# A change to a kernel

A Trainium2 kernel in Tile. Each change is traced through the code before it is run; then its result is given, and at the end why.

## The inputs

From the reference program:

~~~python
D_MODEL = 1024
BATCH = 1
SEQ = 256
DEPTH = 2
EPS = 1e-6
HEAD_DIM = 64
ATTN_PATTERNS = ((128, 1), (512, 4), (2048, 16))
N_ATTN_GROUPS = 3
HEADS_PER_GROUP = 8
N_ATTN_HEADS = N_ATTN_GROUPS * HEADS_PER_GROUP
ATTN_WIDTH = N_ATTN_HEADS * HEAD_DIM
ATTN_OUT_WIDTH = HEADS_PER_GROUP * HEAD_DIM
ROPE_THETA = 10000.0
SSD_WIDTH = 2 * D_MODEL
SSD_HEAD_DIM = 64
SSD_HEADS = SSD_WIDTH // SSD_HEAD_DIM
SSD_GROUPS = 8
SSD_HEADS_PER_GROUP = SSD_HEADS // SSD_GROUPS
SSD_STATE = 128
SSD_CHUNK = 128
SSD_CONV = 4
SSD_XBC_WIDTH = SSD_WIDTH + 2 * SSD_GROUPS * SSD_STATE
LRU_BLOCKS = 16
LRU_BLOCK_WIDTH = 80
LRU_WIDTH = LRU_BLOCKS * LRU_BLOCK_WIDTH
LRU_CONV = 4
LRU_C = 8.0
N_BRANCHES = 3
IN_SPLITS = (ATTN_WIDTH, ATTN_WIDTH, ATTN_WIDTH, SSD_WIDTH, SSD_XBC_WIDTH, SSD_HEADS,
             LRU_WIDTH, LRU_WIDTH, N_BRANCHES * D_MODEL)
IN_COLS = sum(IN_SPLITS)
MOE_GROUPS = 4
EXPERTS_PER_GROUP = 8
N_EXPERTS = MOE_GROUPS * EXPERTS_PER_GROUP
TOP_K = 2
~~~

## The kernel

This version passes the check below. Parts that the changes do not touch are left out, as marked.

~~~python
import math
from collections import deque
from contextlib import ExitStack, nullcontext
import numpy as np
import concourse.bass as bass
import concourse.tile as tile
from concourse import mybir
F32 = mybir.dt.float32
F32R = mybir.dt.float32r
I32 = mybir.dt.int32
AF = mybir.ActivationFunctionType
OP = mybir.AluOpType
AX = mybir.AxisListType
DEPTH = 2
EPS = 1e-6
NEG = -1e30
CAP = 64
N_PAGES, N_HALF = 42, 11
DENSE, BRANCH, OUT, MOE = (4, 8), (99, 9), (99, 4), (99, 0)
IF_AT, MOE_IF, MOE_CLAIM, MOE_LAST = 8, 6, 7, 3
LEAD, OUT_LEAD = 4, 3
Q0, K0, V0, Z0, X0, DT0, LG0, LX0, MG0 = 0, 1536, 3072, 4608, 6656, 10752, 10784, 12064, 13344
def _chunks():
    ch = []
    def put(kind, i, c0, n=512):
        ch.append((kind, i, [(c0, c0 + n)]))
    b0, c0 = X0 + 2048, X0 + 3072
    for s in range(2):
        put("B", s, b0 + 512 * s)
        put("C", s, c0 + 512 * s)
        put("X", 2 * s, X0 + 1024 * s)
        put("X", 2 * s + 1, X0 + 1024 * s + 512)
        for i in (2 * s, 2 * s + 1):
# ... lines 34 to 36 left out
    for hp in range(4):
        for kind, base in (("q", Q0), ("k", K0)):
            ch.append((kind, hp, [(base + (8 * g + 2 * hp + j) * 64 + 32 * e, base + (8 * g + 2 * hp + j) * 64 + 32 * e + 32)
                                  for e in range(2) for g in range(3) for j in range(2)]))
    for n in range(2):
        put("m", (n, 1), MG0 + 1024 + 512 * n)
    put("lx", 0, LX0)
    put("lx", 1, LX0 + 512)
    ch.append(("lxg", 0, [(LX0 + 1024, LX0 + 1280), (LG0, LG0 + 256)]))
    put("lg", 0, LG0 + 256)
    put("lg", 1, LG0 + 768)
# ... lines 48 to 51 left out
CHUNKS = _chunks()
CHUNK_W = [sum(hi - lo for lo, hi in pieces) for _, _, pieces in CHUNKS]
CHUNK_AT = [1024 * sum(CHUNK_W[:i]) for i in range(len(CHUNKS) + 1)]
def _straddles(i):
    return 0 < i < 10 and (128 * i) % 80 != 0
LRU_B = [0]
for _i in range(10):
    LRU_B.append(LRU_B[-1] + (4 if _straddles(_i) else 2))
_COLS = {}
_nc = 0
# ... lines 62 to 65 left out
NCOL = _nc
MODC = _COLS["cw"][0]
_CONST = {}
def _consts():
    i = np.arange(128)
    parts = []
    def put(name, a):
        off = sum(p.shape[1] for p in parts)
        _CONST[name] = (off, off + a.shape[1])
        parts.append(np.ascontiguousarray(a, dtype=np.float32))
    le = (i[:, None] <= i[None, :]).astype(np.float32)
    put("ident", np.eye(128))
# ... lines 78 to 88 left out
    for dil, win in ((1, 128), (4, 512), (16, 2048)):
        d = 128 + i[:, None] - np.arange(256)[None, :]
        masks.append(np.where((d >= 0) & (d <= win) & (d % dil == 0), 0.0, NEG))
    put("mask", np.concatenate(masks, axis=1))
    return np.concatenate(parts, axis=1)
CONSTS = _consts()
EARLY = _CONST["mask"][0]
def bc(ap, shape):
    return ap.to_broadcast(shape)
class Pages:
    def __init__(self, pool, n):
        self.pool, self.n, self.live, self.on_free = pool, n, 0, None
    def get(self, shape, dtype, name):
        assert self.live < self.n, name
        self.live += 1
        return self.pool.tile(shape, dtype, name=name, tag="page")
    def free(self, n=1):
        self.live -= n
        if self.on_free:
            self.on_free()
class Ring:
    def __init__(self, nc, pages, loads):
        self.nc, self.pages, self.loads = nc, pages, deque(loads)
        self.ready = deque()
        self.reserve = 0
        self.ahead = 8
        pages.on_free = self.pump
        self.on = False
    def start(self):
        self.on = True
        self.pump()
    def pump(self):
        while self.on and self.loads and len(self.ready) < self.ahead and self.pages.live < self.pages.n - self.reserve:
            self.issue()
    def issue(self):
        shape, src = self.loads.popleft()
        t = self.pages.get(shape, F32, "w")
        self.last = self.nc.sync.dma_start(t, src).ins
        self.ready.append(t)
    def take(self):
        if not self.ready:
            self.issue()
        t = self.ready.popleft()
        self.pump()
        return t
class Side:
    def __init__(self):
        self.clock, self.threads = 0, []
    def add(self, gen):
        self.threads.append([self.clock, gen])
    def tick(self, most=3):
        self.clock += 1
        n = 0
        for t in list(self.threads):
            if n >= most:
                break
            if t[0] <= self.clock:
                n += 1
                try:
                    t[0] = self.clock + next(t[1])
                except StopIteration:
                    self.threads.remove(t)
    def drain(self, keep=0):
        while len(self.threads) > keep:
            self.tick(99)
def trunk(tc, a, out):
    nc = tc.nc
    ctx = ExitStack()
    with ctx:
        cpool = ctx.enter_context(tc.tile_pool(name="const", bufs=1))
        small = ctx.enter_context(tc.tile_pool(name="small", bufs=1))
        ppool = ctx.enter_context(tc.tile_pool(name="pages", bufs=N_PAGES))
        psum = ctx.enter_context(tc.tile_pool(name="ps", bufs=1, space=bass.MemoryType.PSUM))
        Trunk(tc, nc, a, out, cpool, small, ppool, psum).run()
class Trunk:
    def __init__(self, tc, nc, a, out, cpool, small, ppool, psum):
        self.tc, self.nc, self.a, self.out = tc, nc, a, out
        self.cpool, self.small, self.psum = cpool, small, psum
        self.pages = Pages(ppool, N_PAGES)
        self.side = Side()
        self.table_op = None
    def const(self, name):
        lo, hi = _CONST[name]
        return self.cn[:, lo:hi]
    def col(self, l, name):
        lo, hi = _COLS[name]
        if lo < MODC:
            return self.modc[:, l, lo:hi]
        assert l == self.cols_of
        return self.cols[:, lo - MODC:hi - MODC]
    def k(self, shape, name, bufs=2, dtype=F32):
        return self.small.tile(shape, dtype, name=name, tag=name, bufs=bufs)
    def half(self, shape, name, dtype=F32):
        return self.small.tile(shape, dtype, name=name, tag="half", bufs=N_HALF)
    def warm(self, f, after):
        t = self.k([128, 1], "warm", 1)
        self.act(t, after, f, scale=0.0)
    def pm(self):
        t = self.psum.tile([128, 512], F32, name="pm", tag="pm", bufs=4)
        return t
    def ps(self):
        t = self.psum.tile([128, 512], F32, name="pside", tag="pside", bufs=4)
        return t
    def after(self, ins):
        return self.tc.issue_after(ins) if ins else nullcontext()
    def mm(self, o, l, r, start=True, stop=True):
        return self.nc.tensor.matmul(o, l, r, start=start, stop=stop, skip_group_check=True)
    def mm3(self, o, lh, ll, rh, rl, start, stop):
        self.mm(o, lh, rh, start, False)
        self.mm(o, lh, rl, False, False)
        self.mm(o, ll, rh, False, stop)
    def tr(self, o, i):
        self.nc.tensor.transpose(o, i, self.ident)
    def act(self, o, i, f, chain=False, **kw):
        if not chain and f in (AF.Copy, AF.Identity, AF.Square):
            self.nc.scalar.activation(out=o, in_=i, func=f, **kw)
            return
        with self.after(self.table_op):
            self.table_op = self.nc.scalar.activation(out=o, in_=i, func=f, **kw).ins
    def copy(self, o, i):
        self.nc.scalar.activation(out=o, in_=i, func=AF.Copy)
    def tt(self, o, x, y, op):
        self.nc.vector.tensor_tensor(out=o, in0=x, in1=y, op=op)
    def ts(self, o, x, s1, op0, s2=None, op1=None):
        if op1 is None:
            self.nc.vector.tensor_scalar(o, x, s1, None, op0=op0)
        else:
            self.nc.vector.tensor_scalar(o, x, s1, s2, op0=op0, op1=op1)
    def stt(self, o, x, s, y, op0, op1):
        self.nc.vector.scalar_tensor_tensor(out=o, in0=x, scalar=s, in1=y, op0=op0, op1=op1)
    def rmax(self, o, x):
        self.nc.vector.tensor_reduce(out=o, in_=x, axis=AX.X, op=OP.max)
    def rsum(self, o, x):
        self.nc.vector.tensor_reduce(out=o, in_=x, axis=AX.X, op=OP.add)
    def split_act(self, hi, lo, src):
        self.copy(hi, src)
        self.tt(lo, src, hi.bitcast(F32), OP.subtract)
    def run(self):
        nc, a = self.nc, self.a
        self.cn = self.cpool.tile([128, CONSTS.shape[1]], F32, name="cn")
        self.modc = self.cpool.tile([128, DEPTH, MODC], F32, name="modc")
        self.x = [self.pages.get([128, 1024], F32, f"x{b}") for b in range(2)]
        cT = self.cpool.tile([128, 8], F32, name="cT")
        pos = self.cpool.tile([128, 2], I32, name="pos")
        nc.scalar.dma_start(cT, a["c"])
        for b in range(2):
            nc.scalar.dma_start(self.x[b], a["x"][b * 128:(b + 1) * 128])
        nc.scalar.dma_start(self.modc, a["modc"])
        nc.scalar.dma_start(self.cn[:, 0:EARLY], a["consts"][:, 0:EARLY])
        nc.gpsimd.dma_start(pos, a["positions"])
        self.load_cols(0)
        self.ident = self.const("ident")
        self.eps = self.cpool.tile([128, 1], F32, name="eps")
        nc.vector.memset(self.eps, EPS)
        self.ler = self.cpool.tile([128, 128], F32R, name="ler")
        self.oner = self.cpool.tile([128, 1], F32R, name="oner")
        self.gtr = self.cpool.tile([128, 128], F32R, name="gtr")
        self.acol = [self.cpool.tile([128, 32], F32, name=f"acol{l}") for l in range(DEPTH)]
        ca = self.k([128, 8], "ca", 1)
        self.act(ca, cT, AF.Silu)
        self.c32 = self.cpool.tile([128, 8, 32], F32, name="c32")
        self.ca = ca
        jobs = self.jobs = [self.layer_jobs(l) for l in range(DEPTH)]
        loads = []
        for l in range(DEPTH):
            for phase in jobs[l]:
                loads += [j.loads[q] for j, q in phase if q is not None]
            loads += self.expert_loads(l)
        self.ring = Ring(nc, self.pages, loads)
        self.dense_claim()
        self.ring.reserve, self.ring.ahead = 6, 99
        self.ring.start()
        with self.after(self.ring.last):
            nc.sync.dma_start(self.cn[:, EARLY:], a["consts"][:, EARLY:])
        self.pos_in = pos
        for l in range(DEPTH):
            self.layer(l, jobs[l])
        self.final()
    def load_cols(self, l):
        self.cols = self.k([128, NCOL - MODC], "cols", 1)
        self.rows = self.k([128, 100], "rows", 1)
        self.nc.gpsimd.dma_start(self.cols, self.a["cols"][l])
        self.nc.gpsimd.dma_start(self.rows, self.a["rows"][l])
        self.cols_of = l
    def rope_tables(self, pos):
# ... lines 274 to 276 left out
        self.cos = self.cpool.tile([128, 2, 32], F32, name="cos")
        self.sin = self.cpool.tile([128, 2, 32], F32, name="sin")
        self.nsin = self.cpool.tile([128, 2, 32], F32, name="nsin")
        t = self.half([128, 2, 2, 32], "ang")
        ang, kk = t[:, 0], t[:, 1]
        for b in range(2):
# ... lines 283 to 289 left out
        for c in (c1, c2, c3):
            self.stt(ang, kk, -c, ang, OP.mult, OP.add)
        self.ts(ang, ang, math.pi - 1e-6, OP.min, -(math.pi - 1e-6), OP.max)
        self.act(self.sin, ang, AF.Sin)
        self.stt(kk, ang, -1.0, ang, OP.mult, OP.max)
        self.ts(kk, kk, -1.0, OP.mult, math.pi / 2, OP.add)
        self.act(self.cos, kk, AF.Sin)
        self.ts(self.nsin, self.sin, -1.0, OP.mult)
    def ada_job(self, l, n, kind, i):
        return Job(self, "ada", [([128, 2, 512], self.a["ada_w"][l, n, q]) for q in range(4)], (l, n, kind, i))
    def gate_page(self, l, i):
        g = self.gate[l, i] = self.pages.get([128, 1024], F32, "gate")
        src = self.a["ada_b"][l:l + 1, (2 + 3 * i) * 1024:(3 + 3 * i) * 1024]
        self.nc.gpsimd.dma_start(g, bass.AP(tensor=src.tensor, offset=src.offset, ap=[[0, 128], [1, 1024]]))
    def spread(self, p, row, start=True):
        self.mm(p, self.const("le")[0:1], row, start, True)
    def ada_finish(self, job):
        l, n, kind, i = job.arg
        co = self.half([128, 512], "cond")
        p = job.banks[0] if kind == "c" and l == self.l == 0 and i < 16 else self.ps()
        if kind == "g":
            self.copy(co, job.banks[0])
            if i % 2 == 0:
                self.gate_page(l, i // 2)
            g = self.gate[l, i // 2]
            o = g[:, (i % 2) * 512:(i % 2) * 512 + 512]
            self.mm(p, bc(self.const("sel"), [128, 128]), co)
# ... lines 317 to 328 left out
    def rstd(self, o, ss, n):
        self.act(o, ss, AF.Sqrt, scale=1.0 / n, bias=self.eps)
        self.nc.vector.reciprocal(o, o)
    def square(self, b, n, ss, junk):
        self.act(junk, self.x[b][:, 512 * n:512 * n + 512], AF.Square, accum_out=ss[:, n:n + 1])
        if n == 0:
            self.ts(ss[:, 0:1], ss[:, 0:1], 1.0 / 1024, OP.mult, EPS, OP.add)
    def rms(self, ss):
        r = self.k([128, 1], "rs", 4)
        self.act(r, ss[:, 1:2], AF.Sqrt, scale=1.0 / 1024, bias=ss[:, 0:1])
        self.nc.vector.reciprocal(r, r)
        return r
    def norm(self, b, junk):
        ss = self.k([128, 2], "ss", 4)
        for n in range(2):
            self.square(b, n, ss, junk[:, 512 * n:512 * n + 512])
        return self.rms(ss)
    def dense_claim(self):
        self.hT, self.hh, self.hl = [[self.pages.get([128, 4, 256], d, n) for h in range(2)]
                                     for n, d in (("hT", F32), ("hh", F32R), ("hl", F32R))]
    def dense_norm(self, l):
        self.dg = []
        for b in range(2):
            d = self.half([128, 128], "dg")
            self.ts(d, self.ident, self.norm(b, self.hh[b].rearrange("p k t -> p (k t)")), OP.mult)
            self.dg.append(d)
    def dense_x(self, h):
        for kp in (2 * h, 2 * h + 1):
            p = self.ps().rearrange("p (k t) -> p k t", k=2)
            for k in range(2):
                kc = 2 * kp + k
                for b in range(2):
                    self.mm(p[:, k, b * 128:(b + 1) * 128], self.x[b][:, kc * 128:(kc + 1) * 128], self.dg[b])
            self.dense_xT[kp] = p
    def dense_T(self, l, h):
        for i in range(2):
            s = slice(2 * i, 2 * i + 2)
            self.modulate(l, 0, 2 * h + i, self.dense_xT[2 * h + i])
            self.split_act(self.hh[h][:, s], self.hl[h][:, s], self.hT[h][:, s])
            self.prepare_to(2 * h + i + 1 if l else i + 1)
        self.pages.free()
    def modulate(self, l, which, kp, p):
        gs = self.acol[l][:, 16 * which:16 * which + 8]
        sh = self.acol[l][:, 16 * which + 8:16 * which + 16]
        for k in range(2):
            kc = 2 * kp + k
            o = self.hT[kc // 4][:, kc % 4]
            if k:
                self.act(o, p[:, k], AF.Identity, scale=gs[:, kc:kc + 1], bias=sh[:, kc:kc + 1])
            else:
                self.ts(o, p[:, k], gs[:, kc:kc + 1], OP.mult, sh[:, kc:kc + 1], OP.add)
    def x_T(self, kp, xn):
        p = self.ps().rearrange("p (k t) -> p k t", k=2)
        for k in range(2):
            kc = 2 * kp + k
            for b in range(2):
                self.tr(p[:, k, b * 128:(b + 1) * 128], xn[b][:, kc * 128:(kc + 1) * 128])
        return p
    def router_start(self, l):
        gs, sh = self.acol[l][:, 16:24], self.acol[l][:, 24:32]
        wr = self.k([128, 8, 36], "wr", 1)
        self.nc.gpsimd.dma_start(wr, self.a["w_router"][l])
        yield 1
        p = self.ps()
        for kc in range(8):
            self.mm(p[:, 0:36], bc(sh[:, kc:kc + 1], [128, 128]), wr[:, kc], kc == 0, kc == 7)
        self.rbias = self.k([128, 36], "rbias", 1)
        self.tt(self.rbias, p[:, 0:36], self.rows[:, 64:100], OP.add)
        self.tt(wr, wr, bc(gs[:, :, None], [128, 8, 36]), OP.mult)
        self.wr = wr
    def logits(self, n):
        if n == 0:
            self.lbank = self.pm()
        for kp in (2 * n, 2 * n + 1):
            p = self.x_T(kp, self.x)
            o = self.half([128, 2, 256], "xT")
            self.copy(o[:, 0], p[:, 0])
            self.nc.vector.tensor_copy(o[:, 1], p[:, 1])
            for k in range(2):
                kc = 2 * kp + k
                for b in range(2):
                    self.mm(self.lbank[:, b * 36:b * 36 + 36], o[:, k, b * 128:(b + 1) * 128], self.wr[:, kc], kc + b == 0, kc == 7)
    def layer_jobs(self, l):
# ... lines 412 to 436 left out
        loads = []
# ... lines 438 to 445 left out
        B, C, X = ([(j, q) for q in range(4)] for j in (main[0], main[1], main[2]))
# ... lines 447 to 459 left out
        self.ring.ahead, self.ring.reserve = DENSE
# ... lines 461 to 463 left out
    def layer(self, l, phases):
# ... lines 465 to 467 left out
        if l == 0:
            self.gate = {}
            E = mybir.EngineType
# ... lines 471 to 478 left out
        self.ring.ahead, self.ring.reserve = DENSE
# ... lines 480 to 483 left out
    def begin(self, jobs, lead=LEAD):
        self.seq, self.split_to = jobs, 0
        self.prepare_to(lead)
    def prepare_to(self, n):
        while self.split_to < min(n, len(self.seq)):
            j, q = self.seq[self.split_to]
            if q is not None:
                j.prepare(q)
            self.split_to += 1
# ... lines 493 to 530 left out
    def layer_start(self, l):
        self.xbc, self.yT, self.merged, self.rot = {}, {}, {}, {}
        self.lx, self.lg, self.vt = {}, {}, {}
        self.attn_left = 4
        self.ssd_done, self.rz = 0, None
        self.dt = None
    def dt_start(self, l, bank):
        t = self.half([128, 256], "dtT")
        self.copy(t, bank[:, 0:256])
        self.side.add(self.dt_part(l, t))
# ... lines 541 to 558 left out
        av = self.av = self.k([128, 2, 32], "av", 2)
# ... lines 560 to 569 left out
    def chunk_done(self, job):
        l, kind, i = job.arg
        B = job.banks
# ... lines 573 to 583 left out
        elif kind in ("q", "k"):
# ... lines 585 to 594 left out
        elif kind in ("lx", "lxg", "lg"):
# ... lines 596 to 622 left out
    def conv(self, o, src, w, b):
        self.act(o, src, AF.Identity, scale=w[:, 3:4], bias=b)
        for s in (1, 2, 3):
            self.stt(o[:, s:], src[:, :256 - s], w[:, 3 - s:4 - s], o[:, s:], OP.mult, OP.add)
    def rope(self, src, b):
        o = self.half([128, 6, 2, 32], "rot")
        t = self.half([128, 6, 2, 32], "rott")
        s4 = src[:, 0:384].rearrange("p (e h f) -> p e h f", e=2, h=6)
        self.tt(o.rearrange("p h e f -> p e h f"), s4, bc(self.cos[:, b][:, None, None, :], [128, 2, 6, 32]), OP.mult)
        self.tt(t[:, :, 0], s4[:, 1], bc(self.nsin[:, b][:, None, :], [128, 6, 32]), OP.mult)
        self.tt(t[:, :, 1], s4[:, 0], bc(self.sin[:, b][:, None, :], [128, 6, 32]), OP.mult)
        self.tt(o, o, t, OP.add)
        return o
    def attn_pair(self, l, hp):
        yield 1
        T = {}
# ... lines 639 to 652 left out
        sl = [slice(64 * j, 64 * j + 64) for j in range(2)]
# ... lines 654 to 674 left out
        P = [[Pa[:, j], Pb[j]] for j in range(2)]
# ... lines 676 to 685 left out
        py = self.ps()
# ... lines 687 to 707 left out
    def ssd_groups(self, l, groups):
        yield 1
        while self.dt is None:
            yield 1
        for g in groups:
            yield from self.ssd_group(l, g)
        self.pages.free(2)
    def ssd_group(self, l, g):
        Bt = self.xbc["B", g // 4][:, g % 4]
        Ct = self.xbc["C", g // 4][:, g % 4]
        X = self.xbc["X", g // 2]
# ... lines 719 to 721 left out
        R = []
# ... lines 723 to 726 left out
        L = self.pages.get([128, 2, 4, 128], F32, "L")
        D = self.pages.get([128, 1024], F32, "D")
# ... lines 729 to 749 left out
        E = D[:, 768:1024].rearrange("p (j t) -> p j t", j=2)
# ... lines 751 to 808 left out
    def third(self, u, name, dtype=F32):
        return self.pages.get([128, 4, 256], dtype, name) if u < 2 else self.half([128, 2, 256], name, dtype)
# ... lines 811 to 814 left out
        def x(i):
            return self.lx[i // 4][:, i % 4]
        def done(i):
            p = self.lp.pop(i)
            r, ig = self.lr[i // 4][:, i % 4], self.li[i // 4][:, i % 4]
            self.act(r, p[:, 0], AF.Sigmoid, bias=self.col(l, "lbr")[:, i:i + 1])
            self.act(ig, p[:, 1], AF.Sigmoid, bias=self.col(l, "lbi")[:, i:i + 1])
            self.act(self.lt[i // 4][:, i % 4], r, AF.Tanh, scale=self.k8[:, 0, i:i + 1])
            self.tt(ig, ig, x(i), OP.mult)
# ... lines 824 to 840 left out
    def lru(self, l):
# ... lines 842 to 860 left out
        for u in range(3):
# ... lines 862 to 865 left out
            hi, lo = self.third(u, "ylh", F32R), self.third(u, "yll", F32R)
            self.copy(hi, tp[u])
            yield 1
            self.tt(lo, tp[u], hi.bitcast(F32), OP.subtract)
            his.append(hi)
            los.append(lo)
            if u < 2:
                self.pages.free(4)
        self.yT[2] = (his, los)
    def wait(self, b):
        while b not in self.yT:
            self.side.tick(99)
        return self.yT[b]
    def branch_done(self, job):
        l, n, b = job.arg
        B = job.banks
        while self.rz is None:
            self.side.tick(99)
        if n not in self.merged:
            self.merged[n] = self.pages.get([128, 2, 512], F32, "mg")
        mg = self.merged[n]
        for t in range(2):
            if b == 1:
                self.stt(mg[:, t], B[t], self.rz[:, t:t + 1], self.sg[:, t], OP.mult, OP.mult)
            else:
                self.tt(self.sg[:, t], B[t], self.sg[:, t], OP.mult)
                self.tt(mg[:, t], mg[:, t], self.sg[:, t], OP.add)
        self.pages.free()
        if n == 1:
            self.pages.free(2 * min(len(self.yT[b][0]), 2 if b == 2 else 4))
        if b == 2:
            hi = self.pages.get([128, 4, 256], F32R, "mgh")
            lo = self.pages.get([128, 4, 256], F32R, "mgl")
            for u in range(2):
                p = self.ps()
                for t in range(2):
                    for bb in range(2):
                        kc = 2 * u + t
                        self.tr(p[:, t * 256 + bb * 128:t * 256 + bb * 128 + 128], mg[:, bb, kc * 128:(kc + 1) * 128])
                p3 = p.rearrange("p (t f) -> p t f", t=2)
                self.split_act(hi[:, 2 * u:2 * u + 2], lo[:, 2 * u:2 * u + 2], p3)
            self.pages.free()
            self.yT[3 + n] = ([hi], [lo])
            if n == 1:
                self.warm(AF.Sqrt, mg[:, 1, 0:1])
                self.pages.free(4)
    def out_half(self, job, n):
        g = self.gate[job.arg[0], 0]
        sl = slice(512 * n, 512 * n + 512)
        for b in range(2):
            t = self.half([128, 512], "ot")
            self.tt(t, job.banks[2 * n + b], g[:, sl], OP.mult)
            self.tt(self.x[b][:, sl], self.x[b][:, sl], t, OP.add)
        if n == 0:
            self.ss = [self.k([128, 2], "ss", 4) for b in range(2)]
        for b in range(2):
            self.square(b, n, self.ss[b], self.half([128, 512], "sq"))
        self.logits(n)
    def out_done(self, job):
        self.out_half(job, 1)
        self.pages.free(5)
    def expert_loads(self, l):
        a, out = self.a, []
        for i in range(16):
            for w, nq in (("exp_g", 4), ("exp_u", 4), ("exp_d", 4)):
                for q in range(nq):
                    for e in (2 * i, 2 * i + 1):
                        out.append(([128, 2, 512], a[w][l, e, q]))
        return out
    def route(self, l, r):
        nc = self.nc
        R = self.half([128, 8, 64], "route")
        W, self.pos, self.wo = (R[:, i].rearrange("p (b e) -> p b e", b=2) for i in range(3))
        self.W = W
        le = R[:, 3].rearrange("p (b g e) -> p b g e", b=2, g=4)
        o1, o2, lx = (R[:, i].rearrange("p (g e) -> p g e", e=8) for i in range(4, 7))
        gl = self.k([128, 2, 4], "rgl", 1)
        for o, lo, hi in ((gl, 0, 4), (le.rearrange("p b g e -> p b (g e)"), 4, 36)):
            for b in range(2):
                self.stt(o[:, b], self.lbank[:, 36 * b + lo:36 * b + hi], r[b], self.rbias[:, lo:hi], OP.mult, OP.add)
        le = le.rearrange("p b g e -> p (b g) e")
        m = self.k([128, 2, 1], "rm", 1)
        oh = self.k([128, 2, 4], "roh", 1)
        eg = self.k([128, 2, 4], "reg", 1)
        pg = self.k([128, 2, 1], "rpg", 1)
        m1 = self.k([128, 8, 1], "rm1", 1)
        m2 = self.k([128, 8, 1], "rm2", 1)
        def first_max(o, x, mx, wts, r, n):
            t = self.k([128, r, 1], f"rfm{r}", 2)
            self.rmax(mx, x)
            yield
            self.tt(o, x, bc(mx, [128, r, n]), OP.is_equal)
            yield
            self.tt(o, o, bc(wts[:, None, :], [128, r, n]), OP.mult)
            yield
            self.rmax(t, o)
            yield
            self.tt(o, o, bc(t, [128, r, n]), OP.is_equal)
            yield
        def experts():
            yield from first_max(o1, le, m1, self.const("w8"), 8, 8)
            self.stt(lx, o1, -3e38, le, OP.mult, OP.add)
            yield
            yield from first_max(o2, lx, m2, self.const("w8"), 8, 8)
        def groups():
            yield from first_max(oh, gl, m, self.const("w4"), 2, 4)
            self.tt(eg, gl, bc(m, [128, 2, 4]), OP.subtract)
            yield
            self.act(eg, eg, AF.Exp)
            yield
            self.rsum(pg, eg)
            yield
        both = [experts(), groups()]
        while both:
            for g in list(both):
                if next(g, both) is both:
                    both.remove(g)
        r4 = lambda ap: ap.rearrange("p (b g) e -> p b g e", b=2)
        A = self.k([128, 2, 4, 8], "rA", 1, F32R)
        self.tt(lx, o1, o2, OP.add)
        self.tt(A, r4(lx), bc(oh[:, :, :, None], [128, 2, 4, 8]), OP.mult)
        Af = A.rearrange("p b g e -> p (b g e)")
        p2, p3 = self.ps(), self.ps()
# ... lines 989 to 1012 left out
        def rest():
            self.stt(self.wo, self.pos, float(CAP) + 0.5, W, OP.is_gt, OP.mult)
            self.rmax(mf, p3[:, 0:32])
            nc.vector.tensor_copy(self.most, mf)
        return rest
    def moe(self, l):
        nc, ring, pages = self.nc, self.ring, self.pages
# ... lines 1020 to 1031 left out
        def gather(j):
            S = self.half([128, 2, 4, 64], "S", F32R)
# ... lines 1034 to 1036 left out
            for kp in range(4):
# ... lines 1038 to 1042 left out
                for k in range(2):
                    kc = 2 * kp + k
                    o = xe[kc // 4][:, kc % 4]
                    if k % 2:
                        self.act(o, p[:, k], AF.Identity, scale=gs[:, kc:kc + 1], bias=sh[:, kc:kc + 1])
                    else:
                        self.ts(o, p[:, k], gs[:, kc:kc + 1], OP.mult, sh[:, kc:kc + 1], OP.add)
            st[j] = [xe, S]
        def ways_back(j):
            Sf = st[j][1].bitcast(F32)
            p = self.ps()
            for i in range(2):
                for b in range(2):
                    self.tr(p[:, (2 * i + b) * 128:(2 * i + b) * 128 + 128], Sf[:, b, 2 * i:2 * i + 2].rearrange("p e s -> p (e s)"))
            ST = self.half([128, 2, 2, 128], "ST", F32R)
            nc.vector.tensor_copy(ST.rearrange("p i b t -> p (i b t)"), p)
# ... lines 1059 to 1067 left out
        def up_part(i):
# ... lines 1069 to 1071 left out
            for w in range(2):
                p = self.pm()
                for q in range(4):
                    wa, wb = ring.take(), ring.take()
                    for k in range(2):
                        kc = 2 * q + k
                        for e, wt in ((0, wa), (1, wb)):
                            self.mm(p[64 * e:64 * e + 64], xe[kc // 4][:, kc % 4, s0 + 64 * e:s0 + 64 * e + 64], wt[:, k], kc == 0, kc == 7)
                    pages.free(2)
                pb.append(p)
            av = self.half([128, 512], "ea")
            self.act(av, pb[0], AF.Silu)
            self.tt(av, av, pb[1], OP.mult)
            return av
        def turn(av):
            p = self.ps()
            for k in range(4):
                self.tr(p[:, k * 128:(k + 1) * 128], av[:, k * 128:(k + 1) * 128])
            aT = self.half([128, 4, 128], "eaT")
            self.copy(aT.rearrange("p k s -> p (k s)"), p)
            return aT
        def down_part(i, aT, last=False):
            yh, yl = ye
            ws = st[i // 2][2][:, i % 2:i % 2 + 1]
            for n in range(2):
                p = self.pm()
                for q in range(2):
                    wa, wb = ring.take(), ring.take()
                    for k in range(2):
                        kc = 2 * q + k
                        for e, wt in ((0, wa), (1, wb)):
                            self.mm(p[64 * e:64 * e + 64], aT[:, kc, 64 * e:64 * e + 64], wt[:, k], kc == 0, kc == 3)
                    pages.free(2)
                sl = slice(512 * n, 512 * n + 512)
                yt = self.half([128, 512], "yt")
                self.stt(yt, p, ws, g2[:, sl], OP.mult, OP.mult)
                self.split_act(yh[:, sl], yl[:, sl], yt)
                if last:
                    combine(i, n)
        def combine(i, n):
            ST = st[i // 2][1]
            sl = slice(512 * n, 512 * n + 512)
            for b in range(2):
                p = self.ps()
                self.mm(p, ST[:, i % 2, b], ye[0][:, sl], True, False)
                self.mm(p, ST[:, i % 2, b], ye[1][:, sl], False, True)
                self.tt(self.x[b][:, sl], self.x[b][:, sl], p, OP.add)
        xe = [pages.get([128, 4, 256], F32, "xe") for h in range(2)]
        ye = [pages.get([128, 1024], F32R, n) for n in ("yeh", "yel")]
        gather(0)
        ring.ahead, ring.reserve = MOE
        ring.pump()
        rest()
        for i in range(16):
            if i == IF_AT - 1:
                ring.reserve = MOE_IF
            if i == IF_AT:
                self.table_op = None
                self.overflow(l)
                self.table_op = None
                ring.reserve = MOE[1]
            if i == 13:
                ring.reserve = MOE_CLAIM
            av = up_part(i)
            if i == 15:
                self.warm(AF.Sqrt, av[:, 0:1])
            if i:
                for n in range(2):
                    combine(i - 1, n)
            aT = turn(av)
            if i % 2 == 0:
                ways_back(i // 2)
            elif i + 1 < 16:
                gather(i // 2 + 1)
            if i == 14 and l + 1 == DEPTH:
                self.final_gain()
            if i == 14 and l + 1 < DEPTH:
                self.dense_claim()
            if i == 14:
                ring.reserve = MOE_LAST
            if i == 2 and l + 1 < DEPTH:
                self.load_cols(l + 1)
            down_part(i, aT, i == 15)
            if i == 15 and l + 1 < DEPTH:
                self.begin(self.jobs[l + 1][-1], 2)
        pages.free(9)
    def overflow(self, l):
        nc, tc, a = self.nc, self.tc, self.a
        flag = nc.values_load(self.most[0:1, 0:1], min_val=0, max_val=256)
        with tc.If(flag > CAP):
            hT = self.hT = [self.pages.get([128, 4, 256], F32, "hT") for h in range(2)]
            ow = [self.pages.get([128, 2, 512], F32, "ow") for q in range(4)]
            for kp in range(4):
                p = self.ps().rearrange("p (k t) -> p k t", k=2)
                for k in range(2):
                    fs = slice((2 * kp + k) * 128, (2 * kp + k) * 128 + 128)
                    for b in range(2):
                        for i, part in enumerate((self.xnh, self.xnl)):
                            self.mm(p[:, k, b * 128:(b + 1) * 128], part[b][:, fs].bitcast(F32), self.ident, i == 0, i == 1)
                self.modulate(l, 1, kp, p)
            with tc.For_i(0, 32, 1) as e:
                self.table_op = None
                pw = {}
                for w in ("exp_g", "exp_u"):
                    pw[w] = [self.pm(), self.pm()]
                    for q in range(4):
                        t = ow[q]
                        nc.sync.dma_start(t, a[w][l, bass.ds(e, 1), q].rearrange("o p k n -> (o p) k n"))
                        for k in range(2):
                            kc = 2 * q + k
                            for b in range(2):
                                self.mm(pw[w][b], hT[kc // 4][:, kc % 4, b * 128:(b + 1) * 128], t[:, k], kc == 0, kc == 7)
                aT = []
                for b in range(2):
                    av = self.half([128, 512], "oa")
                    self.act(av, pw["exp_g"][b], AF.Silu)
                    self.tt(av, av, pw["exp_u"][b], OP.mult)
                    p = self.ps()
                    for k in range(4):
                        self.tr(p[:, k * 128:(k + 1) * 128], av[:, k * 128:(k + 1) * 128])
                    t = self.half([128, 4, 128], "oaT")
                    self.copy(t.rearrange("p k s -> p (k s)"), p)
                    aT.append(t)
                for n in range(2):
                    pd = [self.pm(), self.pm()]
                    for q in range(2):
                        t = ow[2 * n + q]
                        nc.sync.dma_start(t, a["exp_d"][l, bass.ds(e, 1), 2 * n + q].rearrange("o p k n -> (o p) k n"))
                        for k in range(2):
                            kc = 2 * q + k
                            for b in range(2):
                                self.mm(pd[b], aT[b][:, kc], t[:, k], kc == 0, kc == 3)
                    sl = slice(512 * n, 512 * n + 512)
                    for b in range(2):
                        t = self.half([128, 512], "oy")
                        self.tt(t, pd[b], self.gate[l, 1][:, sl], OP.mult)
                        self.stt(self.x[b][:, sl], t, self.wo[:, b, bass.ds(e, 1)], self.x[b][:, sl], OP.mult, OP.add)
            self.pages.free(6)
    def final_gain(self):
        fg = self.fg = self.pages.get([128, 1024], F32, "fg")
        self.nc.gpsimd.dma_start(fg[0:1], self.a["final_g"])
        for n in range(2):
            p, sl = self.ps(), slice(512 * n, 512 * n + 512)
            self.spread(p, fg[0:1, sl])
            self.copy(fg[:, sl], p)
    def final(self):
        nc, fg = self.nc, self.fg
        for b in range(2):
            o = self.pages.get([128, 1024], F32, "o")
            r = self.norm(b, o)
            for n in range(2):
                sl = slice(512 * n, 512 * n + 512)
                self.stt(o[:, sl], self.x[b][:, sl], r, fg[:, sl], OP.mult, OP.mult)
                nc.sync.dma_start(self.out[b * 128:(b + 1) * 128, sl], o[:, sl])
class Job:
    def __init__(self, T, kind, loads, arg, width=512):
        self.T, self.kind, self.loads, self.arg, self.width = T, kind, loads, arg, width
        self.hl = {}
    def prepare(self, q):
        T = self.T
        w = T.ring.take()
        if self.kind in ("ada", "lru", "dt"):
            self.hl[q] = w
            return
        shape = self.loads[q][0]
        hi = T.pages.get(shape, F32R, "wh")
        lo = T.pages.get(shape, F32R, "wl")
        T.copy(hi, w)
        eng = T.nc.gpsimd if q % 2 and self.kind == "feat" and self.arg[1] in ("B", "C", "X") else T.nc.vector
        eng.tensor_tensor(out=lo, in0=w, in1=hi.bitcast(F32), op=OP.subtract)
        T.pages.free()
        self.hl[q] = (hi, lo)
    def product(self, q):
        T, nq = self.T, len(self.loads)
        if self.kind == "lru":
            T.lru_gates(self.arg[0], q, self.hl.pop(q))
            T.pages.free()
            return
        if self.kind == "ada":
            if q == 0:
                self.banks = [T.ps() if self.arg[0] == T.l == 0 and self.arg[2] == "c" and self.arg[3] < 16 else T.pm()]
            p, w = self.banks[0], self.hl[q]
            for k in range(2):
                kc = 2 * q + k
                r, j = divmod(kc, 4)
                T.mm(p[32 * j:32 * j + 32], T.c32[:, kc], w[:, k], r == 0, r == 1)
            T.pages.free()
            return
        if self.kind == "dt":
            p, w = T.ps(), self.hl.pop(q)
            for kc in range(8):
                r, j = divmod(kc, 4)
                for i, h in enumerate((T.hh, T.hl)):
                    T.mm(p[32 * j:32 * j + 32, 0:256], w[:, kc], h[kc // 4][:, kc % 4].bitcast(F32), r + i == 0, r + i == 2)
            T.pages.free()
            T.dt_start(self.arg[0], p)
            return
        hi, lo = self.hl.pop(q)
        if self.kind == "feat":
            if q == 0:
                self.banks = [T.ps(), T.ps()] if self.arg == (0, "X", 0) else [T.pm(), T.pm()]
            for t in range(4):
                o = self.banks[t // 2][:, (t % 2) * 256:(t % 2) * 256 + 256]
# ... lines 1275 to 1294 left out
        else:
            if q == 0:
                self.banks = [T.pm(), T.pm()]
            for b in range(2):
                bs = slice(b * 128, b * 128 + 128)
                for k in range(2):
# ... lines 1301 to 1305 left out
                    T.mm3(self.banks[b][:, 0:self.width], yh[kc // 4][:, kc % 4, bs], yl[kc // 4][:, kc % 4, bs], hi[:, k], lo[:, k],
                          kc == 0, kc == 2 * nq - 1)
        T.pages.free(2)
    def finish(self):
        T = self.T
        if self.kind in ("lru", "dt"):
            return
        {"ada": T.ada_finish, "tok": T.chunk_done, "feat": T.chunk_done, "branch": T.branch_done,
         "out": T.out_done}[self.kind](self)
def _tiles(w, rows, n):
    lead = w.shape[:-2]
    k = len(lead)
    w = w.reshape(lead + (rows // 256, 2, 128, n, 512))
    return np.ascontiguousarray(w.transpose(tuple(range(k)) + (k + 3, k, k + 2, k + 1, k + 4)))
def lay_out(inp):
    L = DEPTH
    f = {k: np.asarray(v) for k, v in inp.items()}
    def cols(v):
        return v.reshape(L, -1, 128).transpose(0, 2, 1)
    cw = f["ssd_conv_w"].reshape(L, 4, 32, 128).transpose(0, 3, 2, 1).reshape(L, 128, 128)
    lcw = f["lru_conv_w"].reshape(L, 4, 10, 128).transpose(0, 3, 2, 1).reshape(L, 128, 40)
    dsk = np.repeat(f["ssd_d"], 64, axis=1)
    ab = f["ada_b"].reshape(L, 6, 1024)
    mod = [cols(f["norm1_g"]), cols(f["norm2_g"]), cols(ab[:, 1]), cols(ab[:, 0]), cols(ab[:, 4]), cols(ab[:, 3])]
    packed = [cw, cols(f["ssd_conv_b"]), cols(f["ssd_norm_g"]), lcw, cols(f["lru_conv_b"]), cols(f["lru_b_r"]),
              cols(f["lru_b_i"]), cols(f["lru_lambda"]), cols(dsk)]
    row = np.concatenate([f["ssd_dt_bias"], f["ssd_a_log"], f["router_bg"], f["router_be"].reshape(L, 32)], axis=1)
    w_in = f["w_in"]
    chunks = []
    for (_, _, pieces), w in zip(CHUNKS, CHUNK_W):
        c = np.concatenate([w_in[:, :, lo:hi] for lo, hi in pieces], axis=2)
        chunks.append(c.reshape(L, 4, 2, 128, w).transpose(0, 1, 3, 2, 4).reshape(L, 1024 * w))
    w_dt = w_in[:, :, DT0:DT0 + 32].reshape(L, 8, 128, 32)
    full = np.zeros((L, 2, 1280, 1280), np.float32)
    for g, name in enumerate(("lru_w_r", "lru_w_i")):
# ... lines 1341 to 1343 left out
    for i in range(10):
        at, before = slice(128 * i, 128 * i + 128), slice(128 * i - 128, 128 * i)
        for g in range(2):
            blocks.append(full[:, g, at, at])
            if _straddles(i):
                blocks.append(np.concatenate([full[:, g, before, 128 * i:128 * i + 64], full[:, g, at, 128 * i - 64:128 * i]], axis=2))
    br = np.concatenate([f["w_br_ssd"], f["w_br_attn"], f["w_br_lru"]], axis=1)
    router = np.concatenate([f["router_wg"], f["router_we"].reshape(L, 1024, 32)], axis=2)
    arrays = {
        "x": f["x"].reshape(256, 1024),
        "c": f["c"].reshape(8, 128).T,
        "positions": f["positions"].reshape(2, 128).T,
        "consts": CONSTS,
        "modc": np.concatenate(mod, axis=2).transpose(1, 0, 2),
        "cols": np.concatenate(packed, axis=2),
        "rows": np.broadcast_to(row[:, None, :], (L, 128, 100)),
        "ada_b": f["ada_b"],
        "ada_w": _tiles(f["ada_w"], 1024, 12),
        "w_in": np.concatenate(chunks, axis=1),
        "w_dt": w_dt.transpose(0, 2, 1, 3),
        "lru_w": np.stack(blocks, axis=2),
        "w_br": _tiles(br, 3840, 2),
        "w_out": _tiles(f["w_out"], 1024, 2),
        "w_router": router.reshape(L, 8, 128, 36).transpose(0, 2, 1, 3),
        "exp_g": _tiles(f["exp_w_gate"], 1024, 1)[:, :, 0],
        "exp_u": _tiles(f["exp_w_up"], 1024, 1)[:, :, 0],
        "exp_d": _tiles(f["exp_w_down"], 512, 2).reshape(L, 32, 4, 128, 2, 512),
        "final_g": f["final_g"].reshape(1, 1024),
    }
    return {k: np.ascontiguousarray(v) for k, v in arrays.items()}
def kernel(**inputs):
    import concourse.bacc as _bacc
    from concourse.bass_utils import run_bass_kernel_spmd as _run
    nc = _bacc.Bacc("TRN2", target_bir_lowering=False, num_devices=1)
    arrays, args = {}, {}
    for name, arr in lay_out(inputs).items():
        arrays[f"in_{name}_dram"] = arr
        args[name] = nc.dram_tensor(f"in_{name}_dram", arr.shape, mybir.dt.from_np(arr.dtype), kind="ExternalInput").ap()
    out = nc.dram_tensor("out_0_dram", (256, 1024), F32, kind="ExternalOutput").ap()
    with tile.TileContext(nc) as tc:
        trunk(tc, args, out)
    r = _run(nc, [arrays], core_ids=[0])
    return r.results[0]["out_0_dram"].reshape(1, 256, 1024)
~~~

## The check

Each version is built for the chip and then run in the instruction-level simulator with its race detector on. The run must end, and the outputs must be finite and agree with the reference within bounds. A version can fail by a data race, a semaphore race, a deadlock, NaN or inf, wrong values, a read of memory that it has not written, or a refusal by the build. The simulator fills memory that was never written with NaN and refuses most reads of bytes that still belong to an earlier tile. Tile gives a tile its slot at its first write; tiles of one tag take their slots in the order in which the code first writes them, while other ready work may be reordered; a deadlock over slots is found when the kernel is built.

## Change 1, to the kernel above

~~~diff
--- before.py
+++ after.py
@@ -15,7 +15,7 @@
 EPS = 1e-6
 NEG = -1e30
 CAP = 64
-N_PAGES, N_HALF = 42, 11
+N_PAGES, N_DOUBLE, N_HALF = 36, 3, 11
 DENSE, BRANCH, OUT, MOE = (4, 8), (99, 9), (99, 4), (99, 0)
 IF_AT, MOE_IF, MOE_CLAIM, MOE_LAST = 8, 6, 7, 3
 LEAD, OUT_LEAD = 4, 3
@@ -106,9 +106,12 @@
         self.live -= n
         if self.on_free:
             self.on_free()
+class Doubles:
+    def __init__(self, pool, n):
+        self.pool, self.n, self.live = pool, n, 0
 class Ring:
-    def __init__(self, nc, pages, loads):
-        self.nc, self.pages, self.loads = nc, pages, deque(loads)
+    def __init__(self, nc, pages, doubles, loads):
+        self.nc, self.pages, self.doubles, self.loads = nc, pages, doubles, deque(loads)
         self.ready = deque()
         self.reserve = 0
         self.ahead = 8
@@ -118,11 +121,21 @@
         self.on = True
         self.pump()
     def pump(self):
-        while self.on and self.loads and len(self.ready) < self.ahead and self.pages.live < self.pages.n - self.reserve:
+        while self.on and self.loads and len(self.ready) < self.ahead:
+            if len(self.loads[0][0]) == 4:
+                if self.doubles.live == self.doubles.n:
+                    break
+            elif self.pages.live >= self.pages.n - self.reserve:
+                break
             self.issue()
     def issue(self):
         shape, src = self.loads.popleft()
-        t = self.pages.get(shape, F32, "w")
+        if len(shape) == 4:
+            assert self.doubles.live < self.doubles.n
+            self.doubles.live += 1
+            t = self.doubles.pool.tile(shape, F32, name="wd", tag="double")
+        else:
+            t = self.pages.get(shape, F32, "w")
         self.last = self.nc.sync.dma_start(t, src).ins
         self.ready.append(t)
     def take(self):
@@ -158,13 +171,15 @@
         cpool = ctx.enter_context(tc.tile_pool(name="const", bufs=1))
         small = ctx.enter_context(tc.tile_pool(name="small", bufs=1))
         ppool = ctx.enter_context(tc.tile_pool(name="pages", bufs=N_PAGES))
+        dpool = ctx.enter_context(tc.tile_pool(name="doubles", bufs=N_DOUBLE))
         psum = ctx.enter_context(tc.tile_pool(name="ps", bufs=1, space=bass.MemoryType.PSUM))
-        Trunk(tc, nc, a, out, cpool, small, ppool, psum).run()
+        Trunk(tc, nc, a, out, cpool, small, ppool, dpool, psum).run()
 class Trunk:
-    def __init__(self, tc, nc, a, out, cpool, small, ppool, psum):
+    def __init__(self, tc, nc, a, out, cpool, small, ppool, dpool, psum):
         self.tc, self.nc, self.a, self.out = tc, nc, a, out
         self.cpool, self.small, self.psum = cpool, small, psum
         self.pages = Pages(ppool, N_PAGES)
+        self.doubles = Doubles(dpool, N_DOUBLE)
         self.side = Side()
         self.table_op = None
     def const(self, name):
@@ -254,7 +269,7 @@
             for phase in jobs[l]:
                 loads += [j.loads[q] for j, q in phase if q is not None]
             loads += self.expert_loads(l)
-        self.ring = Ring(nc, self.pages, loads)
+        self.ring = Ring(nc, self.pages, self.doubles, loads)
         self.dense_claim()
         self.ring.reserve, self.ring.ahead = 6, 99
         self.ring.start()
@@ -927,10 +942,12 @@
     def expert_loads(self, l):
         a, out = self.a, []
         for i in range(16):
-            for w, nq in (("exp_g", 4), ("exp_u", 4), ("exp_d", 4)):
-                for q in range(nq):
+            for w in ("exp_g", "exp_u"):
+                for q in range(4):
                     for e in (2 * i, 2 * i + 1):
                         out.append(([128, 2, 512], a[w][l, e, q]))
+            for q in range(4):
+                out.append(([128, 2, 2, 512], a["exp_d"][l, i, q]))
         return out
     def route(self, l, r):
         nc = self.nc
@@ -1096,12 +1113,13 @@
             for n in range(2):
                 p = self.pm()
                 for q in range(2):
-                    wa, wb = ring.take(), ring.take()
+                    wd = ring.take()
                     for k in range(2):
                         kc = 2 * q + k
-                        for e, wt in ((0, wa), (1, wb)):
-                            self.mm(p[64 * e:64 * e + 64], aT[:, kc, 64 * e:64 * e + 64], wt[:, k], kc == 0, kc == 3)
-                    pages.free(2)
+                        for e in range(2):
+                            self.mm(p[64 * e:64 * e + 64], aT[:, kc, 64 * e:64 * e + 64], wd[:, e, k], kc == 0, kc == 3)
+                    self.doubles.live -= 1
+                    ring.pump()
                 sl = slice(512 * n, 512 * n + 512)
                 yt = self.half([128, 512], "yt")
                 self.stt(yt, p, ws, g2[:, sl], OP.mult, OP.mult)
@@ -1169,44 +1187,49 @@
                         for i, part in enumerate((self.xnh, self.xnl)):
                             self.mm(p[:, k, b * 128:(b + 1) * 128], part[b][:, fs].bitcast(F32), self.ident, i == 0, i == 1)
                 self.modulate(l, 1, kp, p)
-            with tc.For_i(0, 32, 1) as e:
-                self.table_op = None
-                pw = {}
-                for w in ("exp_g", "exp_u"):
-                    pw[w] = [self.pm(), self.pm()]
-                    for q in range(4):
-                        t = ow[q]
-                        nc.sync.dma_start(t, a[w][l, bass.ds(e, 1), q].rearrange("o p k n -> (o p) k n"))
-                        for k in range(2):
-                            kc = 2 * q + k
-                            for b in range(2):
-                                self.mm(pw[w][b], hT[kc // 4][:, kc % 4, b * 128:(b + 1) * 128], t[:, k], kc == 0, kc == 7)
-                aT = []
-                for b in range(2):
-                    av = self.half([128, 512], "oa")
-                    self.act(av, pw["exp_g"][b], AF.Silu)
-                    self.tt(av, av, pw["exp_u"][b], OP.mult)
-                    p = self.ps()
-                    for k in range(4):
-                        self.tr(p[:, k * 128:(k + 1) * 128], av[:, k * 128:(k + 1) * 128])
-                    t = self.half([128, 4, 128], "oaT")
-                    self.copy(t.rearrange("p k s -> p (k s)"), p)
-                    aT.append(t)
-                for n in range(2):
-                    pd = [self.pm(), self.pm()]
-                    for q in range(2):
-                        t = ow[2 * n + q]
-                        nc.sync.dma_start(t, a["exp_d"][l, bass.ds(e, 1), 2 * n + q].rearrange("o p k n -> (o p) k n"))
-                        for k in range(2):
-                            kc = 2 * q + k
-                            for b in range(2):
-                                self.mm(pd[b], aT[b][:, kc], t[:, k], kc == 0, kc == 3)
-                    sl = slice(512 * n, 512 * n + 512)
+            for par in range(2):
+                with tc.For_i(0, 16, 1) as ep:
+                    self.overflow_expert(l, hT, ow, ep, par)
+            self.pages.free(6)
+    def overflow_expert(self, l, hT, ow, ep, par):
+        nc, a = self.nc, self.a
+        e = ep * 2 + par
+        self.table_op = None
+        pw = {}
+        for w in ("exp_g", "exp_u"):
+            pw[w] = [self.pm(), self.pm()]
+            for q in range(4):
+                t = ow[q]
+                nc.sync.dma_start(t, a[w][l, bass.ds(e, 1), q].rearrange("o p k n -> (o p) k n"))
+                for k in range(2):
+                    kc = 2 * q + k
                     for b in range(2):
-                        t = self.half([128, 512], "oy")
-                        self.tt(t, pd[b], self.gate[l, 1][:, sl], OP.mult)
-                        self.stt(self.x[b][:, sl], t, self.wo[:, b, bass.ds(e, 1)], self.x[b][:, sl], OP.mult, OP.add)
-            self.pages.free(6)
+                        self.mm(pw[w][b], hT[kc // 4][:, kc % 4, b * 128:(b + 1) * 128], t[:, k], kc == 0, kc == 7)
+        aT = []
+        for b in range(2):
+            av = self.half([128, 512], "oa")
+            self.act(av, pw["exp_g"][b], AF.Silu)
+            self.tt(av, av, pw["exp_u"][b], OP.mult)
+            p = self.ps()
+            for k in range(4):
+                self.tr(p[:, k * 128:(k + 1) * 128], av[:, k * 128:(k + 1) * 128])
+            t = self.half([128, 4, 128], "oaT")
+            self.copy(t.rearrange("p k s -> p (k s)"), p)
+            aT.append(t)
+        for n in range(2):
+            pd = [self.pm(), self.pm()]
+            for q in range(2):
+                t = ow[2 * n + q]
+                nc.sync.dma_start(t, a["exp_d"][l, bass.ds(ep, 1), 2 * n + q][:, :, par].rearrange("o p k n -> (o p) k n"))
+                for k in range(2):
+                    kc = 2 * q + k
+                    for b in range(2):
+                        self.mm(pd[b], aT[b][:, kc], t[:, k], kc == 0, kc == 3)
+            sl = slice(512 * n, 512 * n + 512)
+            for b in range(2):
+                t = self.half([128, 512], "oy")
+                self.tt(t, pd[b], self.gate[l, 1][:, sl], OP.mult)
+                self.stt(self.x[b][:, sl], t, self.wo[:, b, bass.ds(e, 1)], self.x[b][:, sl], OP.mult, OP.add)
     def final_gain(self):
         fg = self.fg = self.pages.get([128, 1024], F32, "fg")
         self.nc.gpsimd.dma_start(fg[0:1], self.a["final_g"])
@@ -1367,7 +1390,7 @@
         "w_router": router.reshape(L, 8, 128, 36).transpose(0, 2, 1, 3),
         "exp_g": _tiles(f["exp_w_gate"], 1024, 1)[:, :, 0],
         "exp_u": _tiles(f["exp_w_up"], 1024, 1)[:, :, 0],
-        "exp_d": _tiles(f["exp_w_down"], 512, 2).reshape(L, 32, 4, 128, 2, 512),
+        "exp_d": _tiles(f["exp_w_down"], 512, 2).reshape(L, 16, 2, 4, 128, 2, 512).transpose(0, 1, 3, 4, 2, 5, 6),
         "final_g": f["final_g"].reshape(1, 1024),
     }
     return {k: np.ascontiguousarray(v) for k, v in arrays.items()}
~~~

### Trace

1. Hunks in diff order.
- Constants: `N_PAGES` goes from 42 to 36 and `N_DOUBLE` = 3 is new. `N_HALF` stays 11.
- New `Doubles` counter. `Ring` takes it, and `pump` and `issue` branch on a 4-entry shape. The new tile is `wd`, tag `double`.
- `trunk` opens pool `doubles`; `Trunk` and the `Ring` call pass it on.
- `expert_loads`: gate and up loads are unchanged; the down loads become four `[128, 2, 2, 512]` per pair, from `a["exp_d"][l, i, q]`.
- `down_part`: one `wd` replaces `wa, wb`; the counter is lowered and `ring.pump()` is called.
- `overflow`: the loop of 32 becomes two loops of 16 over `ep`, with the body in `overflow_expert` and `e = ep * 2 + par`.
- `lay_out`: `exp_d` gets a pair axis and a transpose.

2. Space. A page is 1024 fp32 or 4096 bytes per partition, since `[128, 4, 256]`, `[128, 2, 512]` and `[128, 1024]` are all equal. Before: 42 x 4096 = 172032. After: 36 x 4096 + 3 x 8192 = 147456 + 24576 = 172032. Both sizes are multiples of 128 bytes, so padding adds nothing. The total is the same to the byte.

3. Host layout. Does the new array hold the right weights? `_tiles` on (L, 32, 512, 1024) with n = 2 reshapes to (L,32,2,2,128,2,512) and transposes to (L, 32, n, q, 128, k, 512). The reshape to (L,16,2,4,128,2,512) splits the expert into pair and parity and merges n and q into 2n+q. `transpose(0, 1, 3, 4, 2, 5, 6)` gives (L, 16, 4, 128, parity, k, 512). Hence `[l, i, q]` is `[128, 2, 2, 512]`, which equals the load shape, and `wd[:, e, k]` is expert 2i+e, block k, 512 columns. For i = 0, e = 1, that is expert 1, as `wb` was. For i = 15, it is expert 31. The `ascontiguousarray` at the end makes the strides real.

4. Load order against take order. `expert_loads` queues for each pair 16 pages (g q0 e0, q0 e1, and so on, then u), then doubles 0, 1, 2, 3. `up_part` takes two per q for each of two weights, or 16. `down_part` takes n=0 q=0, n=0 q=1, n=1 q=0, n=1 q=1, or indices 0 to 3. `kc = 2 * q + k` runs 0..3 per n, and start and stop sit on kc 0 and 3. Each half of the output still uses its own 64 partitions and its own start, so the PSUM groups are as before.

5. Could `issue` trip the doubles assertion? `take` issues only when `ready` is empty. Every live double is either in `ready` or the single one being used by `down_part`, which is lowered after its two k trips. With `ready` empty at a take, live is 0 of 3. `pump` breaks when live equals 3. First trip: doubles 0, 1, 2 are queued and 3 is blocked. After double 0, live is 2 and `ring.pump()` issues 3. From there the head is the next pair's g page. The sequence repeats to i = 15, whose last double is followed by layer 1's loads or by nothing.

6. Could a blocked head starve `up_part`? The queue is first-in, first-out, and pages for pair i+1 come after the doubles of pair i. `up_part(i+1)` runs after `down_part(i)` has taken all four doubles of i, so its pages are at the head, issued by pump or by take. A blocked head only shortens prefetch.

7. Slot cycle. A fourth `wd` is traced only after the matmuls reading the first one have been traced and the count lowered. Its DMA therefore waits on earlier matmuls whose own operands are loaded by earlier DMAs. A `wd` DMA queued behind it on `nc.sync` is later in code order. The wait goes backwards in code each time, so no cycle follows. The completion of the `wd` DMA is awaited as that tile's read-after-write edge; queue order is not relied on.

8. Does any other load have four entries and land in the double pool by mistake? The ada loads are `[128, 2, 512]`. The shapes in `layer_jobs` are left out; `Job.prepare` uses them for page-tag tiles. The dt use `w[:, kc]` with a 32-column array fits three entries. The lru shape is not visible, though `lru_w` per layer is (128, blocks, 128), which slices to three.

9. Page count, MoE part. `moe` ends with `pages.free(9)`. At i = 7 reserve is 6: `up_part(7)` uses 16 pages, so live falls and pump stops at 30 at the latest. `overflow` then gets 2 + 4 = 6: at most 30 to 36, and the assertion tests live before the increment, so the last sees at most 35 < 36. At i = 13 reserve 7 limits live to 29; `dense_claim` takes 6, reaching at most 35. Then reserve 3: pump stops at 33. `begin(..., 2)`: 33, hi 34, lo 35, free 34; second 35, 36, free 35. If both prepares split their weights this fits exactly. These figures are relative to n, so the same steps held at 42.

10. Page count, mixer part. Here the absolute peak matters: the ring may shrink to nothing, but x, hh and hl, xbc, yT, L, D, lru pages and weight splits must fit 36. Visible figures: x 2, hh and hl 4, up to 8 for `yT[1]`, 2 for `L` and `D`, xbc about 8, and `LEAD` 4 splits at 2 each for 8, or near 32. Lifetimes in `ssd_group`, `attn_pair`, `lru` and `layer` are left out, and not all of these overlap in full. An excess would trip `assert self.live < self.n` in the build. No printed line shows an excess. This stays open as a possible refusal.

11. Overflow DMA. `a["exp_d"][l, bass.ds(ep, 1), 2 * n + q]` is (1, 128, 2, 2, 512); `[:, :, par]` removes the parity axis, giving (1, 128, 2, 512) for the same rearrange. Partition step is 2048, k step 512, last step 1, and the target `ow` is `[128, 2, 512]`. ep reaches 15 at most, inside 16.

12. Expert index. `e = ep * 2 + par`: first loop 0, 2, ..., 30; second 1, 3, ..., 31. Together all 32, each once. `exp_g`, `exp_u` and `wo` are indexed by e, with maximum 31. Accumulation into `x` changes only in order.

13. State across the two loops. `ow` and `hT` are claimed outside the loops; `ow` is rewritten by the second loop's DMAs, after the first loop's reads, with Tile's tracked dependency between. `self.table_op = None` opens each body, so no edge names an instruction of the other loop. `pages.free(6)` follows both loops.

14. Names. `overflow_expert` binds `nc, a`; `hT`, `ow`, `ep`, `par` are arguments. `self.doubles` is set in `Trunk.__init__` before `run` builds the `Ring`. `ring` in `down_part` is `moe`'s local name. fp32 `wd` slices are SBUF moving operands of 512 columns, the Trainium skill's limit for one PSUM bank.

15. Weighing. Nothing certain is found. The one open place is the peak of live pages against 36 in the mixer, whose lines are partly left out; it would show as a build refusal. The riskiest new access is `wd[:, e, k]`, closed by the transpose of step 3 together with the take order of step 4. The forecast is that the version passes.

Verdict before the run: it passes the check (chance of passing: 71 in 100).

### Result

The version deadlocked.

~~~text
DeadlockException: Deadlock detected!
Tile oa_7808 (needed by I-7701, BassTileConditionalBlock from kernel.py::1179) is waiting for a slot of tag 'half' of pool 'small' (bufs=11); only 3 of that tag's slots are held (by ST_7435, S_7574, route_6316), but this control-flow block can't start until as many are free as its body uses.
Tile wd_8059 (needed by I-8060, InstDMACopy from kernel.py::139) is waiting for a slot of tag 'double' of pool 'doubles' (bufs=3); all of that tag's slots are held by wd_7664, wd_7675, wd_7681.
If the tiles on a line above must be live at the same time, raise bufs= for their tag or give some of them another tag.
  line 1406, in kernel: with tile.TileContext(nc) as tc:
~~~

## Trying a fix

The `If` block, I-7701, waits for `half` slots: ST_7435, S_7574 and route_6316 hold 3 of 11, leaving 8. One expert body writes 2 `oa`, 2 `oaT` and 4 `oy`, or 8 tiles, which just fitted. `for par in range(2)` traces that body twice, so the block draws 16; capped at `bufs`, likely 11. `S` and `ST` are still read by `combine` after the block, so they cannot leave first. The waiting wd_8059 follows: wd_7664, wd_7675 and wd_7681 are likely prefetches for `down_part(8)`, behind the block. The repair here traces one body over 32 experts and keeps one load per pair. Putting the expert axis after the partition in `exp_d` gives both an adjacent pair slice and an address linear in `e`; more `half` slots would cost space.

~~~diff
--- before.py
+++ after.py
@@ -948,5 +948,5 @@
                         out.append(([128, 2, 512], a[w][l, e, q]))
             for q in range(4):
-                out.append(([128, 2, 2, 512], a["exp_d"][l, i, q]))
+                out.append(([128, 2, 2, 512], a["exp_d"][l, q, :, 2 * i:2 * i + 2]))
         return out
     def route(self, l, r):
@@ -1188,11 +1188,9 @@
                             self.mm(p[:, k, b * 128:(b + 1) * 128], part[b][:, fs].bitcast(F32), self.ident, i == 0, i == 1)
                 self.modulate(l, 1, kp, p)
-            for par in range(2):
-                with tc.For_i(0, 16, 1) as ep:
-                    self.overflow_expert(l, hT, ow, ep, par)
+            with tc.For_i(0, 32, 1) as e:
+                self.overflow_expert(l, hT, ow, e)
             self.pages.free(6)
-    def overflow_expert(self, l, hT, ow, ep, par):
+    def overflow_expert(self, l, hT, ow, e):
         nc, a = self.nc, self.a
-        e = ep * 2 + par
         self.table_op = None
         pw = {}
@@ -1221,5 +1219,5 @@
             for q in range(2):
                 t = ow[2 * n + q]
-                nc.sync.dma_start(t, a["exp_d"][l, bass.ds(ep, 1), 2 * n + q][:, :, par].rearrange("o p k n -> (o p) k n"))
+                nc.sync.dma_start(t, a["exp_d"][l, 2 * n + q, :, bass.ds(e, 1)].rearrange("p o k n -> p (o k) n"))
                 for k in range(2):
                     kc = 2 * q + k
@@ -1391,5 +1389,5 @@
         "exp_g": _tiles(f["exp_w_gate"], 1024, 1)[:, :, 0],
         "exp_u": _tiles(f["exp_w_up"], 1024, 1)[:, :, 0],
-        "exp_d": _tiles(f["exp_w_down"], 512, 2).reshape(L, 16, 2, 4, 128, 2, 512).transpose(0, 1, 3, 4, 2, 5, 6),
+        "exp_d": _tiles(f["exp_w_down"], 512, 2).reshape(L, 32, 4, 128, 2, 512).transpose(0, 2, 3, 1, 4, 5),
         "final_g": f["final_g"].reshape(1, 1024),
     }
~~~

The block again draws 8 `half` tiles against 8 free slots, and no tile is added. Host and device agree: `[l, q, :, 2 * i:2 * i + 2]` is `[128, 2, 2, 512]`, expert before k block. The new risks are a dynamic slice behind the partition axis and another slot cycle in layer 1 that this deadlock hid. The page assertions already ran, since the message comes as the context closes. Both risks look small. Chance of passing: 86 in 100.

The patched version passed the check.

The run confirms that one traced body fits beside the three held tiles and that 36 pages and 3 doubles suffice; it was not run on a chip. The patch cures the fault for the check, giving up the two loops of 16 and the pair-first layout. It does not print the capped count. "Still read by `combine`" is true of `ST`; `S` is read in `ways_back`. "One load per pair" is four, one per q.

## Why change 1 failed

The rule comes from the message: up to a likely cap, a control-flow block starts only when as many slots of a tag are free as its body draws. Its count is not printed. A cap at the tag's buffers is likely, since one loop already draws 8 `pm` tiles from 4 buffers and builds. The old body's 8 `half` tiles fitted the 8 free slots exactly; the body traced twice draws 16.

On a chip. The build stops while the instructions are being ordered, so no program exists and nothing reaches a chip.

The trace in hindsight. Step 13 stopped short. It asks about "State across the two loops" and covers `ow`, `hT`, `table_op` and `pages.free(6)`, but never the `self.half` tiles drawn inside the body. Step 1 noted that `N_HALF` stays 11, and no later step counted against it. The draws could be counted before the run; the rule for the block is known from the message.

Step 7's "no cycle follows" holds for the `wd` waits that it followed, and the patched version keeps them. No step asked whether the If, which must start as a unit, can wait for slots whose last readers come later in the code. Step 15's "The one open place" was therefore wrong, and so was its forecast.

Step 10's open page count is settled: the patched version keeps 36 pages and passes, so that suspicion was no fault.

To carry over. When a change adds tile draws to a control-flow block, as by tracing a loop body twice inside a `tc.If`, count the tiles of each tag that the whole block now draws, with a likely cap at that tag's `bufs`. To be on the safe side, keep that count within `bufs` less the tiles written before the block that are still needed in it or after it.
